# A change to a kernel

A Trainium2 kernel in Tile. Each change is traced through the code before it is run; then its result is given, and at the end why.

## The inputs

From the reference program:

~~~python
D_MODEL = 1024
BATCH = 1
SEQ = 256
DEPTH = 2
PLE_DIM = 256
HEAD_DIM = 64
DIFF_HEADS = 4
DIFF_QK = 2 * HEAD_DIM
DIFF_V = 2 * HEAD_DIM
FOX_HEADS = 4
FOX_DIM = HEAD_DIM
RET_HEADS = 4
RET_DIM = HEAD_DIM
WA = DIFF_HEADS * DIFF_V
WB = FOX_HEADS * FOX_DIM
WC = RET_HEADS * RET_DIM
MIX_WIDTH = WA + WB + WC
IN_SIZES = (DIFF_HEADS * DIFF_QK, DIFF_HEADS * DIFF_QK, WA, WB, WB, WB, FOX_HEADS, WC, WC, WC, WC)
IN_COLS = sum(IN_SIZES)
Q_BLOCK = 128
RET_CHUNK = 128
RET_THETA = 10000.0
D_FF_DENSE = 2816
N_EXPERTS = 8
TOP_K = 2
D_FF_EXPERT = 3584
N_DENSE = (DEPTH + 1) // 2
N_MOE = DEPTH // 2
EPS = 1e-6
NEG_INF = -1e30
kernel_name = "hymba_diff_fox_retnet_moe_trunk"
_drawn_inputs = setup_inputs
def setup_inputs(seed: int = 0) -> dict:
    key = jax.random.key(seed)
    ks = jax.random.split(key, 26)
    f32 = jnp.float32
    def nrm(k, shape, scale):
        return jax.random.normal(k, shape, f32) * scale
    def gain(k, shape):
        return 1.0 + 0.05 * jax.random.normal(k, shape, f32)
    return {
        "x": nrm(ks[0], (BATCH, SEQ, D_MODEL), 1.0),
        "p": nrm(ks[1], (DEPTH, BATCH, SEQ, PLE_DIM), 1.0),
        "norm_mix": gain(ks[2], (DEPTH, D_MODEL)),
        "w_in": nrm(ks[3], (DEPTH, D_MODEL, IN_COLS), D_MODEL ** -0.5),
        "b_forget": 3.0 + 0.5 * jax.random.normal(ks[4], (DEPTH, FOX_HEADS), f32),
        "lambda_q1": nrm(ks[5], (DEPTH, HEAD_DIM), 0.1),
        "lambda_k1": nrm(ks[6], (DEPTH, HEAD_DIM), 0.1),
        "lambda_q2": nrm(ks[7], (DEPTH, HEAD_DIM), 0.1),
        "lambda_k2": nrm(ks[8], (DEPTH, HEAD_DIM), 0.1),
        "diff_subln": gain(ks[9], (DEPTH, DIFF_V)),
        "ret_gn": gain(ks[10], (DEPTH, WC)),
        "w_out": nrm(ks[11], (DEPTH, MIX_WIDTH, D_MODEL), MIX_WIDTH ** -0.5),
        "norm_ffn": gain(ks[12], (DEPTH, D_MODEL)),
        "dense_w_gate": nrm(ks[13], (N_DENSE, D_MODEL, D_FF_DENSE), D_MODEL ** -0.5),
        "dense_w_up": nrm(ks[14], (N_DENSE, D_MODEL, D_FF_DENSE), D_MODEL ** -0.5),
        "dense_w_down": nrm(ks[15], (N_DENSE, D_FF_DENSE, D_MODEL), D_FF_DENSE ** -0.5),
        "router": nrm(ks[16], (N_MOE, D_MODEL, N_EXPERTS), D_MODEL ** -0.5),
        "moe_w_gate": nrm(ks[17], (N_MOE, N_EXPERTS, D_MODEL, D_FF_EXPERT), D_MODEL ** -0.5),
        "moe_w_up": nrm(ks[18], (N_MOE, N_EXPERTS, D_MODEL, D_FF_EXPERT), D_MODEL ** -0.5),
        "moe_w_down": nrm(ks[19], (N_MOE, N_EXPERTS, D_FF_EXPERT, D_MODEL), D_FF_EXPERT ** -0.5),
        "ple_norm": gain(ks[20], (DEPTH, D_MODEL)),
        "ple_gate": nrm(ks[21], (DEPTH, D_MODEL, D_MODEL), D_MODEL ** -0.5),
        "ple_proj": nrm(ks[22], (DEPTH, PLE_DIM, D_MODEL), PLE_DIM ** -0.5),
        "final_norm": gain(ks[23], (D_MODEL,)),
    }
def setup_inputs(seed=0):
    import zlib
    import numpy as np
    out = dict(_drawn_inputs(seed))
    spreads = {}
    factors = {'ple_norm': 4.411}
    for name, (base, spread) in spreads.items():
        noise = np.random.default_rng([zlib.crc32(name.encode()), seed]).standard_normal(out[name].shape)
        drawn = base * np.exp(spread * noise) if base else spread * noise
        out[name] = __import__('jax').numpy.asarray(drawn.astype(out[name].dtype))
    for name, factor in factors.items():
        out[name] = (out[name] * factor).astype(out[name].dtype)
    return out
~~~

## The kernel

This version passes the check below. Parts that the changes do not touch are left out, as marked.

~~~python
import math
from contextlib import ExitStack, nullcontext
import numpy as np
import concourse.bass as bass
import concourse.tile as tile
from concourse import mybir
from concourse.bass import ds
from concourse._compat import with_exitstack
FT = mybir.dt.float32
FR = mybir.dt.float32r
I32 = mybir.dt.int32
AF = mybir.ActivationFunctionType
OP = mybir.AluOpType
PSUM = bass.MemoryType.PSUM
D = 1024
S = 256
NT = 2
KD = D // 128
DEPTH = 2
PLE = 256
FD = 2816
FE = 3584
NE = 8
N1 = NE - 1
CAP = 128
PCAP = 64
NPACK = 3
ORDER = (0, 6, 5, 1, 4, 3, 2)
EPS = 1e-6
NEG = -1e30
QA, KA, VA, QB, KB, VB, FB, QC, KC, VC, GC, END = 0, 512, 1024, 1536, 1792, 2048, 2304, 2308, 2564, 2820, 3076, 3332
_WIDTHS = [("ident", 128), ("mask", 384), ("tri", 128), ("cos", 256), ("sin", 256), ("decay", 4 * 256),
           ("slots", 128), ("below", 64), ("crow", 3), ("experts", 8), ("slots2", 128),
           ("base", NT * (NE - 1)), ("tok", NT)]
_AT = {}
# ... lines 36 to 39 left out
NCONST = _n
WMAX = 8 * 260
def _constants():
    c = np.zeros((128, NCONST), np.float32)
    def put(name, a):
        lo, hi = _AT[name]
        c[:, lo:hi] = np.asarray(a, np.float64).reshape(128, hi - lo)
# ... lines 47 to 57 left out
    for t in range(NT):
        for w, sc in ((0, 1.0), (1, 0.125)):
            r = slice(t * 128, (t + 1) * 128)
            cs[:, t, w, :32] = cs[:, t, w, 32:] = co[r] * sc
            sn[:, t, w, :32] = -si[r] * sc
            sn[:, t, w, 32:] = si[r] * sc
    put("cos", cs)
    put("sin", sn)
# ... lines 66 to 80 left out
    put("base", np.broadcast_to(np.tile(np.arange(NE - 1) * 128 + 1, NT), (128, NT * (NE - 1))))
# ... lines 82 to 84 left out
def hymba_trunk(ctx: ExitStack, tc: tile.TileContext, A: dict, out: bass.AP, stop=None, dump=None):
    nc = tc.nc
    V, G, ACT, PE = nc.vector, nc.gpsimd, nc.scalar, nc.tensor
    pool = lambda name, bufs=1, **k: ctx.enter_context(tc.tile_pool(name=name, bufs=bufs, **k))
    scoped = lambda name, bufs=1, side="left": tc.tile_pool(name=name, bufs=bufs, side=side, reuse_waits="tile")
# ... lines 90 to 94 left out
    def mmtile():
        return psum.tile([128, 512], FT, name="mm", tag="mm")
    def aux():
        return psum.tile([128, 512], FT, name="aux", tag="aux")
    h = cp.tile([128, NT, D], FT, name="h")
    ident = cp.tile([128, 128], FT, name="ident")
    mhalf = cp.tile([128, 8], FT, name="mhalf")
    G.memset(mhalf, -0.5)
    ones = cp.tile([128, 128], FT, name="ones")
    G.memset(ones, 1.0)
    C = {}
    def load(t, src):
        nc.sync.dma_start(t, src)
        return t
    def const(name, p):
        lo, hi = _AT[name]
        C[name] = load(p.tile([128, hi - lo], FT, name="c_" + name), A["consts"][:, lo:hi])
        return C[name]
    def bcast(row, n, p, name, **k):
        return load(p.tile([128, n], FT, name=name, **k),
                    bass.AP(tensor=row.tensor, offset=row.offset, ap=[[0, 128], [1, n]]))
    HALF = (slice(0, 512), slice(512, 1024))
    def load_x(t):
        for n in range(2):
            load(h[:, t, HALF[n]], A["x"][0, t * 128:(t + 1) * 128, HALF[n]])
    g_row = gp.tile([128, D], FT, name="gain")
# ... lines 121 to 127 left out
    class Ring:
        def __init__(self, p, raw, parts):
            self.p, self.parts = p, parts
            self.pools = [[p, raw, 0]]
        def widen(self, p, raw):
            self.pools.append([p, raw, round(raw * min(q[2] / q[1] for q in self.pools))])
        def buffer(self, at=None):
            q = min(self.pools, key=lambda q: (q[2] + 1) / q[1]) if at is None else self.pools[at]
            q[2] += 1
            return q[0].tile([128, WMAX], FT, name="raw", tag="raw", bufs=q[1])
        def fetch(self, src, nk, n, pieces=1, at=None):
            r = self.buffer(at)
            v = r[:, :nk * n].rearrange("p (k n) -> p k n", k=nk)
            w = src.rearrange("(k p) n -> p k n", p=128)
            for j in range(pieces):
                k = slice(j * nk // pieces, (j + 1) * nk // pieces)
                load(v[:, k], w[:, k])
            return v, nk, n
        def unit(self, src, nk=None, n=None, scale=None, pieces=1, halves=2, at=None):
            v, nk, n = self.fetch(src, nk, n, pieces, at) if not isinstance(src, tuple) else src
            m = nk // halves
            his, los = (self.p.tile([128, WMAX], FR, name=z, tag=z, bufs=self.parts)[:, :nk * n]
# ... lines 150 to 166 left out
    def mm(o, a, b, start, stop):
        return PE.matmul(o, a, b, start=start, stop=stop, skip_group_check=True)
# ... lines 169 to 181 left out
    def tok_mm(o, x, ks, unit, n0, n, t, start, stop):
        r = slice(t * 128, (t + 1) * 128)
        return steps(o, unit, ks, lambda w, j: w[:, j, n0:n0 + n], x, r, True, start, stop)
    def col_mm(o, x, ks, unit, c0, start, stop):
        steps(o, unit, ks, lambda w, j: w[:, j, c0:c0 + 128], x, slice(0, S), False, start, stop)
    def split(hi, lo, src):
        ins = ACT.copy(hi, src)
        V.tensor_tensor(lo, src, hi.bitcast(FT), op=OP.subtract)
        return ins
    def rsqrt_mean(ss, n, scale=1.0):
        v = small.tile([128, 8], FT, name="rs_v")
        r = small.tile([128, 8], FT, name="rs_r")
        G.tensor_scalar(v[:, :n], ss, scale, EPS, op0=OP.mult, op1=OP.add)
        G.tensor_tensor(r[:, :n], v[:, :n], mhalf[:, :n], op=OP.pow)
        return r
    sums = {}
    def squares(t, c):
        ss = small.tile([128, 1], FT, name="rms_ss", bufs=8)
        sq = work.tile([128, 512], FT, name="sq")
        ACT.activation(sq[:, :c.stop - c.start], h[:, t, c], AF.Square, accum_out=ss)
        if t in sums:
            tot = small.tile([128, 1], FT, name="rms_tot")
            G.tensor_tensor(tot, sums[t], ss, op=OP.add)
            ss = tot
        sums[t] = ss
    def add_h(t, c, a, scale=None):
        if scale is None:
            V.tensor_tensor(h[:, t, c], h[:, t, c], a, op=OP.add)
        else:
            V.scalar_tensor_tensor(h[:, t, c], a, scale, h[:, t, c], op0=OP.mult, op1=OP.add)
        squares(t, c)
    def rms_scale(t):
        return rsqrt_mean(sums.pop(t), 1, 1.0 / D)[:, :1]
    def scale_row(r, p):
        ps = aux()
        for t in range(NT):
            mm(ps[:, t * 128:(t + 1) * 128], r[t].to_broadcast([128, 128]), ident, True, True)
        row = p.tile([128, S], FT, name="scale_row", bufs=1)
        ACT.copy(row, ps[:, :S])
        return row
    def turn(src, x, t, k0=0, n=4):
        ps = aux()
        for j in range(n):
            PE.transpose(ps[:, j * 128:(j + 1) * 128], src[:, j * 128:(j + 1) * 128], ident)
        v = ps[:, :n * 128].rearrange("p (k n) -> p k n", k=n)
        r = slice(t * 128, (t + 1) * 128)
        return split(x[0][:, k0:k0 + n, r], x[1][:, k0:k0 + n, r], v)
    def gain(row):
        return bcast(row, D, gp, "gain")
    def new_x(p):
        xh = p.tile([128, KD, S], FR, name="xh", tag="xh")
        xl = p.tile([128, KD, S], FR, name="xl", tag="xl")
        return xh, xl
    def rows_turned(p, xnp, g):
        x = new_x(p)
        for t in range(NT):
            xn = xnp.tile([128, D], FT, name="xn", tag="xn")
            for n in range(2):
                V.tensor_tensor(xn[:, HALF[n]], h[:, t, HALF[n]], g[n] if isinstance(g, list) else g[:, HALF[n]],
                                op=OP.mult)
                turn(xn[:, HALF[n]], x, t, 4 * n)
        return x, [rms_scale(t) for t in range(NT)]
    KS = (4, 6, 0, 2)
    def mixer(i, ring, xp, xnp, mp, wk, first=None):
# ... lines 246 to 250 left out
        K = {}
# ... lines 252 to 268 left out
        def constants(c0):
            if c0 == QC:
                if i == 0:
                    const("tri", cp)
                K["crow"] = const("crow", mp)
                K["cos"], K["sin"] = const("cos", mp), const("sin", mp)
                K["mask"] = const("mask", mp)
                K["decay"] = const("decay", mp)
            elif c0 == VC:
                K["rgn"] = bcast(A["ret_gn"][i], 256, mp, "rgn")
                diff_lambda()
        def col_half(c0, o, half):
            u = ring.unit(win[:, c0 + half * 256:c0 + half * 256 + 256], 8, 256)
            for j in range(2):
                ps = mmtile()
                col_mm(ps[:, :S], x, range(8), u, j * 128, True, True)
                V.tensor_tensor(o[:, 2 * half + j], ps[:, :S], r_row, op=OP.mult)
        otok = [xnp.tile([128, D], FT, name="xn", tag="xn") for t in range(NT)]
        PARTS = ((0, 128, slice(0, 128), slice(0, 128)), (128, 384, slice(128, 256), slice(0, 256)))
        def scores_pair(q, k, extra=None):
            pss = [aux() for j in range(2)]
            for n, (a, b, qs, ks) in enumerate(PARTS):
                for j in range(2):
                    mm(pss[j][:, a:b], q(j)[:, qs], k(j)[:, ks], n == 0, extra is None)
            if extra is not None:
                for a, b, qs, ks in PARTS:
                    for j in range(2):
                        mm(pss[j][:, a:b], extra(j)[0][:, qs], extra(j)[1][:, ks], False, True)
            return pss
        def softmax_head(ps, s):
            nz = wk.tile([128, 384], FT, name="nz")
            nm = small.tile([128, 2], FT, name="nm")
            for j, (a, b) in enumerate(((0, 128), (128, 384))):
                V.tensor_tensor_reduce(nz[:, a:b], ps[:, a:b], K["mask"][:, a:b], scale=-0.125, scalar=3e38,
                                       op0=OP.add, op1=OP.min, accum_out=nm[:, j:j + 1])
            e = wk.tile([128, 384], FT, name="e", bufs=6)
            for j, (a, b) in enumerate(((0, 128), (128, 384))):
                ACT.activation(e[:, a:b], nz[:, a:b], AF.Exp, bias=nm[:, j:j + 1], scale=-1.0,
                               accum_out=s[:, j:j + 1])
            return e
        def turn_w(w):
            ps = aux()
            for j in range(3):
                PE.transpose(ps[:, j * 128:(j + 1) * 128], w[:, j * 128:(j + 1) * 128], ident)
            wt = wk.tile([128, 384], FT, name="wt")
            ACT.copy(wt, ps[:, :384])
            return wt
        def av(o, wt, v, c0, n):
            c = slice(c0, c0 + n)
            mm(o[:, 0], wt[:, :128], v[:, 0, c], True, True)
            mm(o[:, 1], wt[:, 128:256], v[:, 0, c], True, False)
            mm(o[:, 1], wt[:, 256:], v[:, 1, c], False, True)
        va = mp.tile([128, NT, 512], FT, name="va")
        qa = mp.tile([128, 4, S], FT, name="qa")
        ka = mp.tile([128, 4, S], FT, name="ka")
        def diff_lambda():
            lq = mp.tile([128, 4, 64], FT, name="lq")
# ... lines 326 to 330 left out
            ls = small.tile([128, 2], FT, name="ls")
            le = small.tile([128, 2], FT, name="le")
            nlam = mp.tile([128, 1], FT, name="nlam")
            lj = wk.tile([128, 64], FT, name="lj", bufs=1)
# ... lines 335 to 340 left out
        def diff_scores(p):
            s = small.tile([128, 4], FT, name="ds")
            r = [slice(64 * j, 64 * j + 64) for j in range(2)]
            pss = scores_pair(lambda j: qa[r[j], p], lambda j: ka[r[j], p])
            es = [softmax_head(pss[j], s[:, 2 * j:2 * j + 2]) for j in range(2)]
            V.reciprocal(s, s)
# ... lines 347 to 353 left out
        def diff_out(p):
# ... lines 355 to 358 left out
            ss = small.tile([128, 2], FT, name="dss")
            for t in range(NT):
                sq = wk.tile([128, 128], FT, name="sq", bufs=1)
# ... lines 362 to 366 left out
        vb = mp.tile([128, NT, 256], FT, name="vb")
        fb = mp.tile([128, NT, 4], FT, name="fb")
        qkb = mp.tile([128, 4, S], FT, name="qkb")
        def vb_evict(t, ps):
            ACT.activation(vb[:, t], ps[:, :256], AF.Copy, scale=r[t])
            V.scalar_tensor_tensor(fb[:, t], ps[:, 256:260], r[t], bf, op0=OP.mult, op1=OP.add)
        def fox_rows():
            fz = small.tile([128, NT, 4], FT, name="fz", bufs=1)
            fe = small.tile([128, NT, 4], FT, name="fe", bufs=1)
# ... lines 376 to 381 left out
            sp = wk.tile([128, 2, NT, 4, 32], FT, name="rot_a", bufs=1)
            G.memset(sp, 0.0)
            for z, sc in ((0, 8.0), (1, -8.0)):
                c = 2 - 2 * z
                V.tensor_scalar(sp[:, z, :, :, c:c + 2], fe[:, :, :, None].to_broadcast([128, NT, 4, 2]), sc, None,
                                op0=OP.mult)
            for z in range(2):
# ... lines 389 to 394 left out
                rh = wk.tile([128, S], FR, name="row_h", bufs=1)
                row = mp.tile([128, S], FR, name=f"row{z}")
                ACT.copy(rh, ps[:, :S])
                rt = wk.tile([128, S], FT, name="row_t", bufs=1)
# ... lines 399 to 401 left out
        def fox_scores(p):
            r = [slice(64 * j, 64 * j + 64) for j in range(2)]
            rr = [slice(32 * (2 * p + j), 32 * (2 * p + j) + 4) for j in range(2)]
            pss = scores_pair(lambda j: qkb[r[j], p], lambda j: qkb[r[j], 2 + p],
                              lambda j: (K["row", 0][rr[j]], K["row", 1][rr[j]]))
            for j in range(2):
                s = small.tile([128, 2], FT, name="fs", bufs=4)
                e = softmax_head(pss[j], s)
                V.reciprocal(s, s)
                K["e", 2 * p + j] = e, s
        def fox_out(hd):
            e, s = K.pop(("e", hd))
            wt = turn_w(e)
            ps = aux()
            o = ps[:, :128].rearrange("p (t n) -> p t n", t=NT)
            av(o, wt, vb, hd * 64, 64)
            for t in range(NT):
                V.tensor_scalar(otok[t][:, 512 + hd * 64:576 + hd * 64], o[:, t], s[:, t:t + 1], None, op0=OP.mult)
        qkc = mp.tile([128, 4, S], FT, name="qkc")
        vc = mp.tile([128, NT, 256], FT, name="vc")
        gc = mp.tile([128, NT, 256], FT, name="gc")
        oc = mp.tile([128, NT * 4, 64], FT, name="oc")
        def rotate(t, ps):
# ... lines 425 to 427 left out
            a = wk.tile([128, 2, 4, 64], FT, name="rot_a", bufs=1)
            b = wk.tile([128, 2, 4, 64], FT, name="rot_b", bufs=1)
# ... lines 430 to 440 left out
        def ret_scores(hd):
            dec = K["decay"].rearrange("p (h n) -> p h n", h=4)
            r = slice(64 * (hd % 2), 64 * (hd % 2) + 64)
            q, k = qkc[r, hd // 2], qkc[r, 2 + hd // 2]
            ps = aux()
            mm(ps[:, :256], k[:, :128], q, True, True)
            mm(ps[:, 256:384], k[:, 128:], q[:, 128:], True, True)
            at = wk.tile([128, 384], FT, name="at", bufs=4)
            V.tensor_tensor(at[:, :256], ps[:, :256], dec[:, hd], op=OP.mult)
            V.tensor_tensor(at[:, 256:], ps[:, 256:384], dec[:, hd, :128], op=OP.mult)
            K["at", hd] = at
        def ret_out():
# ... lines 453 to 457 left out
            mu = small.tile([128, 8], FT, name="mu", bufs=1)
# ... lines 459 to 461 left out
            sq = wk.tile([128, 2, 4, 64], FT, name="rot_b", bufs=1).rearrange("p w h d -> p (w h) d")
            ACT.activation(sq, oc, AF.Square)
            va8 = small.tile([128, 8], FT, name="va8", bufs=1)
# ... lines 465 to 470 left out
        def gc_evict(t, ps):
            ACT.activation(gc[:, t], ps[:, :256], AF.Silu, scale=r[t])
# ... lines 473 to 479 left out
        fox_scores(0)
        tok_chunks((VC, 256, lambda t, ps: V.tensor_scalar(vc[:, t], ps[:, :256], r[t], None, op0=OP.mult)))
        fox_scores(1)
        col_half(QA, qa, 0)
# ... lines 484 to 494 left out
        col_half(KA, ka, 1)
        tok_chunks((VA, 512, lambda t, ps: ACT.activation(va[:, t], ps, AF.Copy, scale=r[t])))
        diff_scores(2)
        diff_out(0)
# ... lines 499 to 502 left out
        def turn_o(k):
            for t in range(NT):
                turn(otok[t][:, k * 128:(k + 2) * 128], ox, t, k, 2)
# ... lines 506 to 515 left out
    def project_out(i, ring, ox, after=None, before=None):
# ... lines 517 to 529 left out
    def ple_turned(i, p):
        pt = p.tile([128, NT, 2 * PLE], FT, name="ptok", tag="xn")[:, :, :PLE]
        for t in range(NT):
            load(pt[:, t], A["p"][i, 0, t * 128:(t + 1) * 128, :])
        px = p.tile([128, 2, 2, S], FR, name="px", tag="xn")
        px = px[:, 0], px[:, 1]
        for t in range(NT):
            turn(pt[:, t], px, t, 0, 2)
        return px
    def ple_part(pp, px, u, t, n):
        ps = mmtile()
        last = tok_mm(ps, px, range(2), u, n * 512, 512, t, True, True)
        ACT.copy(pp[:, t, HALF[n]], ps)
        return last
    def ple_rows(pp, px, u):
        for t in range(NT):
            for n in range(2):
                ple_part(pp, px, u, t, n)
    def ple_gate(i, ring, at=None):
        g = load(small.tile([128, KD], FT, name="gcol", bufs=2), A["ple_norm"][i].rearrange("(k p) -> p k", p=128))
        w = A["ple_gate"][i]
        raws = [[ring.fetch(w[kk * 512:(kk + 1) * 512, n * 512:(n + 1) * 512], 4, 512, at=at)
                 for kk in range(2)] for n in range(2)]
        return lambda n, kk: ring.unit(raws[n][kk], scale=g[:, 4 * kk:4 * kk + 4])
    def ple(xp, pp, wk, gate, done=None):
        x = new_x(xp)
# ... lines 556 to 568 left out
        for n in range(2):
            if n > 0:
                us = [gate(n, kk) for kk in range(2)]
            for t in range(NT):
                w = 256 if done and n == t == 1 else 512
                for c0 in range(n * 512, (n + 1) * 512, w):
# ... lines 575 to 578 left out
                    sg = wk.tile([128, 512], FT, name="ple_sg")[:, :w]
# ... lines 580 to 584 left out
    def dense(ring, xp, xnp, fp, between):
# ... lines 586 to 590 left out
        NF = FD // 256
        prev = None
        def down(f, hx):
            u = ring.unit(wd[f * 256:(f + 1) * 256, :], 2, D)
            for t in range(NT):
                for n in range(2):
                    tok_mm(y[t][n], hx, range(2), u, n * 512, 512, t, f == 0, f == NF - 1)
                    if f == NF - 1:
                        add_h(t, HALF[n], y[t][n], r[t])
        for f in range(NF):
# ... lines 601 to 603 left out
            hx = (fp.tile([128, 2, S], FR, name="hh"), fp.tile([128, 2, S], FR, name="hl"))
# ... lines 605 to 612 left out
            for j in range(2):
                sg = fp.tile([128, S], FT, name="sg")
# ... lines 615 to 629 left out
    def routing(ring, ep, logits, g, below, experts, base, tok, fill):
        below = below.rearrange("p (e j) -> p e j", e=NE)
        xrow = ring.buffer()[:, :NT * D].rearrange("p (t d) -> p t d", t=NT)
        lg = ep.tile([128, NT, NE], FT, name="lg", bufs=1)
        rank = ep.tile([128, NT, NE], FT, name="rank", bufs=1)
        sel = ep.tile([128, NT, NE], FT, name="sel", bufs=1)
        gate = ep.tile([128, NT, NE], FT, name="gate", bufs=1)
        slot = ep.tile([128, NT, NE], FT, name="slot", bufs=1)
        s1 = ep.tile([128, 4], FT, name="s1", bufs=1)
        rs = ep.tile([128, NT], FT, name="rs", bufs=1)
        def row(t, n):
            V.tensor_tensor(xrow[:, t, HALF[n]], h[:, t, HALF[n]], g[:, HALF[n]], op=OP.mult)
        for t in range(NT):
            l = lg[:, t]
            V.tensor_copy(l, logits[t][:, :NE])
            G.tensor_copy(rs[:, t:t + 1], rms_scale(t))
            cmp = ep.tile([128, 2, NE, NE], FT, name="cmp", bufs=2)
# ... lines 647 to 660 left out
        xd = dp.tile([S, D], FT, name="xd")
        rsd = dp.tile([S, 1], FT, name="rsd")
        listed = dp.tile([NE * 128 + S, 1], I32, name="listed")
        nobody = ep.tile([128, NE + NT], I32, name="nobody", bufs=1)
        G.memset(nobody, 0)
        G.dma_start(listed.rearrange("(p k) o -> p (k o)", p=128), nobody)
        for t in range(NT):
            G.dma_start(xd[t * 128:(t + 1) * 128, :], xrow[:, t])
            G.dma_start(rsd[t * 128:(t + 1) * 128, :], rs[:, t:t + 1])
        ps = aux()
# ... lines 671 to 679 left out
        def gates():
            for t in range(NT):
                V.tensor_scalar(lg[:, t], lg[:, t], rs[:, t:t + 1], None, op0=OP.mult)
                V.tensor_reduce(s1[:, t:t + 1], lg[:, t], axis=mybir.AxisListType.X, op=OP.max, negate=True)
                ex = ep.tile([128, NE], FT, name="ex", bufs=2)
                ACT.activation(ex, lg[:, t], AF.Exp, bias=s1[:, t:t + 1])
                V.scalar_tensor_tensor(ex, ex, 1.0, sel[:, t], op0=OP.mult, op1=OP.mult,
                                       accum_out=s1[:, 2 + t:3 + t])
                V.reciprocal(s1[:, 2 + t:3 + t], s1[:, 2 + t:3 + t])
                V.tensor_scalar(gate[:, t], ex, s1[:, 2 + t:3 + t], None, op0=OP.mult)
            in_places(gate, gate_at)
        cnt = ps[:, 2 * NE:3 * NE]
        key = ep.tile([128, NE], FT, name="key", bufs=1)
        who = ep.tile([128, N1, N1], FT, name="who", bufs=1)
        hot = ep.tile([128, N1, N1], FT, name="hot_at", bufs=1)
        place = ep.tile([128, N1], FT, name="place", bufs=1)
        who_f = ep.tile([1, N1], FT, name="who_f", bufs=1)
        who_i = ep.tile([1, N1], I32, name="who_i", bufs=1)
        slot_at = ep.tile([128, NT, N1], FT, name="slot_at", bufs=1)
        gate_at = ep.tile([128, NT, N1], FT, name="gate_at", bufs=1)
        caps = ep.tile([128, NE], FT, name="caps", bufs=1)
        cmax = ep.tile([128, 1], FT, name="cmax", bufs=1)
        cmax_i = ep.tile([1, 1], I32, name="cmax_i", bufs=1)
        sq = [128, N1, N1]
        counts = ep.tile([128, NE], FT, name="counts", bufs=1)
        code = ep.tile([128, NT, N1], FT, name="code", bufs=1)
        dest = ep.tile([128, 2, NT], FT, name="dest", bufs=1)
        none = ep.tile([128, 2, NT], FT, name="none", bufs=1)
        dest_i = ep.tile([128, 2, NT], I32, name="dest_i", bufs=1)
        tok_i = ep.tile([128, NT], I32, name="tok_i", bufs=1)
        rows_i = ep.tile([128, N1], I32, name="rows_i", bufs=1)
        V.tensor_copy(counts, cnt)
        def in_places(src, dst):
            for t in range(NT):
                V.tensor_tensor(who, hot, src[:, t, None, 1:].to_broadcast(sq), op=OP.mult)
                V.tensor_reduce(dst[:, t], who, axis=mybir.AxisListType.X, op=OP.add)
        def places():
            V.scalar_tensor_tensor(key, counts, float(NE), experts, op0=OP.mult, op1=OP.add)
            V.tensor_tensor(who, key[:, 1:, None].to_broadcast(sq), key[:, None, 1:].to_broadcast(sq), op=OP.is_gt)
            V.tensor_reduce(place, who, axis=mybir.AxisListType.X, op=OP.add)
            V.tensor_tensor(hot, place[:, None, :].to_broadcast(sq), experts[:, :N1, None].to_broadcast(sq),
                            op=OP.is_equal)
            V.tensor_tensor(who[0:1], hot[0:1], experts[0:1, None, 1:].to_broadcast([1, N1, N1]), op=OP.mult)
            V.tensor_reduce(who_f, who[0:1], axis=mybir.AxisListType.X, op=OP.add)
            V.tensor_copy(who_i, who_f)
            in_places(slot, slot_at)
            V.memset(caps[:, :1], 0.0)
            V.tensor_scalar(caps[:, 1:], place, float(NPACK), float(PCAP - CAP), op0=OP.is_lt, op1=OP.mult)
            V.tensor_tensor(key, counts, caps, op=OP.subtract)
            V.tensor_reduce(cmax, key, axis=mybir.AxisListType.X, op=OP.max)
            V.tensor_copy(cmax_i, cmax[0:1])
            list_rows()
        def list_rows():
            for c, cap in ((slice(0, NPACK), PCAP), (slice(NPACK, N1), CAP)):
                V.tensor_scalar(code[:, :, c], slot_at[:, :, c], float(cap), None, op0=OP.is_lt)
            V.scalar_tensor_tensor(code, slot_at, -0.5, code, op0=OP.is_gt, op1=OP.mult)
# ... lines 736 to 750 left out
            for p0 in range(0, 128, PCAP):
                for j in range(NPACK):
                    G.dma_start(rows_i[p0:p0 + PCAP, j:j + 1], listed[j * 128:j * 128 + PCAP, :])
        return xrow, slot, gate, rs, cmax_i, gates, places, who_i, slot_at, gate_at, caps, xd, rsd, rows_i
    def moe(ring, ep, slots, slots2, experts, routed, ready, before_end):
        xrow, slot, gate, rs, cmax_i, gates, places, who_i, slot_at, gate_at, caps, xd, rsd, rows_i = routed
        wg, wu, wd = A["moe_w_gate"][0], A["moe_w_up"][0], A["moe_w_down"][0]
        def rows(w, e, r0, n, c):
            if isinstance(e, int):
                return w[e, r0:r0 + n, c]
            return w[ds(e, 1), r0:r0 + n, c].rearrange("o r c -> (o r) c")
        todo = []
        def step():
            if todo:
                todo.pop(0)()
        class Job:
            at = None
            def __init__(self, e, col, gcol, xrow):
                self.e, self.col, self.gcol, self.xrow = e, col, gcol, xrow
                self.y = None
            def tiles(self):
                self.pe = ep.tile([128, NT, 128], FT, name="pe")
                self.pt = ep.tile([128, NT, 128], FR, name="pt")
                self.rs = ep.tile([128, 1], FT, name="rs_slot")
            def choose(self, names):
                for t in range(NT):
                    V.tensor_scalar(self.pe[:, t], names, self.col(t), None, op0=OP.is_equal)
            def gathered(self, ps, at, k, n):
                for t in range(NT):
                    mm(ps[:, at:at + n], self.xrow[:, t, k * 128:(k + 1) * 128], self.pe[:, t, :n], t == 0, t == NT - 1)
            def back(self):
                ps = aux()
                for t in range(NT):
                    PE.transpose(ps[:, t * 128:(t + 1) * 128], self.pe[:, t], ident)
                ACT.copy(self.pt, ps[:, :256].rearrange("p (t n) -> p t n", t=NT))
            def scales(self):
                ps = aux()
                for t in range(NT):
                    mm(ps[:, :1], self.pe[:, t], rs[:, t:t + 1], t == 0, t == NT - 1)
                ACT.copy(self.rs, ps[:, :1])
            def prepare(self):
                self.tiles()
                xh, xl = (ep.tile([128, KD, 128], FR, name="xgh"), ep.tile([128, KD, 128], FR, name="xgl"))
                self.x = xh, xl
                def gather(k0):
                    ps = aux()
                    for j in range(4):
                        self.gathered(ps, j * 128, k0 + j, 128)
                    split(xh[:, k0:k0 + 4], xl[:, k0:k0 + 4], ps.rearrange("p (k n) -> p k n", k=4))
                return [lambda: self.choose(slots), lambda: gather(0), lambda: gather(4), self.scales, self.back]
            def unit(self, src, nk, n, pieces=1):
                return ring.unit(src, nk, n, pieces=pieces, halves=1, at=self.at)
            def passes(self, os, x, ks, unit, start, stop):
                ks = list(ks)
                (wh,), (wl,) = unit
                for z, (w, xs) in enumerate(((wh, x), (wl, x[:1]))):
                    for n, o in enumerate(os):
                        q = [(y[:, k], w[:, j, n * 512:(n + 1) * 512]) for j, k in enumerate(ks) for y in xs]
                        for i, (a, b) in enumerate(q):
                            mm(o, a, b, start and z == i == 0, stop and z == 1 and i == len(q) - 1)
            def up(self, part, c0, n):
                w = (wg, wu)[part]
                ps = [mmtile() for z in range(n // 512)]
                nk = 2048 // n
                for k in range(0, KD, nk):
                    u = (ready.pop(0) if ready else
                         self.unit(rows(w, self.e(), k * 128, nk * 128, slice(c0, c0 + n)), nk, n))
                    self.passes(ps, self.x, range(k, k + nk), u, k == 0, k == KD - nk)
                    step()
                return ps
            def gate_out(self, ps, n):
                self.sg = ep.tile([128, 1024], FT, name="sg", bufs=1)
                for z in range(n // 512):
                    ACT.activation(self.sg[:, HALF[z]], ps[z], AF.Silu, scale=self.rs)
            def up_out(self, ps, n):
                for z in range(n // 512):
                    V.scalar_tensor_tensor(self.sg[:, HALF[z]], ps[z], self.rs, self.sg[:, HALF[z]], op0=OP.mult,
                                           op1=OP.mult)
                return self.sg
            def turn(self, sg, n):
                ps = [aux() for z in range(n // 512)]
                for j in range(n // 128):
                    PE.transpose(ps[j // 4][:, j % 4 * 128:j % 4 * 128 + 128], sg[:, j * 128:(j + 1) * 128], ident)
                return ps
            def hidden(self, ps, n):
                hx = (ep.tile([128, 8, 128], FR, name="hxh", bufs=1), ep.tile([128, 8, 128], FR, name="hxl", bufs=1))
                for z in range(n // 512):
                    k = slice(4 * z, 4 * z + 4)
                    split(hx[0][:, k], hx[1][:, k], ps[z].rearrange("p (k n) -> p k n", k=4))
                return hx
            def down_units(self, c0, n, pieces):
                return [self.unit(rows(wd, self.e(), r, 256, slice(0, D)), 2, D, pieces)
                        for r in range(c0, c0 + n, 256)]
            def down(self, c0, hx, us):
                if c0 == 0:
                    self.y = [aux() for n in range(2)]
                for i, u in enumerate(us):
                    self.passes(self.y, hx, range(2 * i, 2 * i + 2), u, c0 == i == 0,
                           c0 + (i + 1) * 256 == FE)
                if c0 + len(us) * 256 == FE:
                    self.scatter()
            def scatter(self):
                yx = (ep.tile([128, D], FR, name="yxh", tag="hxh", bufs=1),
                      ep.tile([128, D], FR, name="yxl", tag="hxl", bufs=1))
                for n in range(2):
                    split(yx[0][:, HALF[n]], yx[1][:, HALF[n]], self.y[n])
                def add(t, n):
                    ps = aux()
                    for z in range(2):
                        mm(ps, self.pt[:, t], yx[z][:, HALF[n]], z == 0, z == 1)
                    V.scalar_tensor_tensor(h[:, t, HALF[n]], ps, self.gcol(t), h[:, t, HALF[n]], op0=OP.mult,
                                           op1=OP.add)
                for t in range(NT):
                    for n in range(2):
                        todo.append(lambda t=t, n=n: add(t, n))
        class Late(Job):
            at = 0
        class Listed(Job):
            names, n = slots, 128
            def __init__(self, j):
                super().__init__(lambda: es[j], lambda t: slot_at[:, t, j:j + 1], lambda t: gate_at[:, t, j:j + 1], None)
                self.j = j
            def fetch(self):
                self.tiles()
                self.xg = gp.tile([128, D], FT, name="gain")
                for n, o, src in ((self.n, self.xg, xd), (128, self.rs, rsd)):
                    G.indirect_dma_start(o[:n], None, src[:, :],
                                         bass.IndirectOffsetOnAxis(ap=rows_i[:n, self.j:self.j + 1], axis=0))
            def turned(self, ps, at, k):
                PE.transpose(ps[:, at:at + self.n], self.xg[:self.n, k * 128:(k + 1) * 128], ident[:self.n, :self.n])
            def prepare(self):
                xh, xl = (ep.tile([128, KD, 128], FR, name="xgh"), ep.tile([128, KD, 128], FR, name="xgl"))
                self.x = xh, xl
                def turn(k0):
                    ps = aux()
                    for j in range(4):
                        self.turned(ps, j * 128, k0 + j)
                    split(xh[:, k0:k0 + 4], xl[:, k0:k0 + 4], ps.rearrange("p (k n) -> p k n", k=4))
                return [lambda: self.choose(self.names), lambda: turn(0), lambda: turn(4), self.back]
        class Halves(Listed):
            names, n = slots2, PCAP
            def prepare(self):
                self.x = ep.tile([128, KD, PCAP], FT, name="xgp", tag="xgh")
                def turn():
                    ps = aux()
                    for k in range(KD):
                        self.turned(ps, k * PCAP, k)
                    ACT.copy(self.x, ps.rearrange("p (k n) -> p k n", k=KD))
                return [lambda: self.choose(self.names), turn, self.back]
            def unit(self, src, nk, n, pieces=1):
                return self.early.pop(0) if self.early else ring.fetch(src, nk, n, pieces)[0]
            early = ()
            def begin(self, n):
                self.early = [ring.fetch(rows((wg, wu)[i % 2], self.e(), i // 2 * 256, 256, slice(0, 1024)), 2, 1024,
                                         at=1)[0] for i in range(n)]
            def passes(self, os, x, ks, w, start, stop):
                for n, o in enumerate(os):
                    for j, k in enumerate(ks):
                        r = slice(j % 2 * PCAP, (j % 2 + 1) * PCAP)
                        mm(o[r], x[:, k], w[:, j, n * 512:(n + 1) * 512], start and j < 2, stop and j >= len(ks) - 2)
            def up(self, part, c0, n):
                if part == 0:
                    self.out = [mmtile() for z in range(n // 512)]
                nk = 2048 // n
                for k in range(part * KD // 2, (part + 1) * KD // 2, nk):
                    c = slice(c0, c0 + n)
                    us = [self.unit(rows(w, self.e(), k * 128, nk * 128, c), nk, n) for w in (wg, wu)]
                    for z, o in enumerate(self.out):
                        for j in range(nk):
                            for q, w in enumerate(us):
                                mm(o[q * PCAP:(q + 1) * PCAP], self.x[:, k + j], w[:, j, HALF[z]], k + j == 0,
                                   k + j == KD - 1)
                    step()
                    step()
                return self.out
            def gate_out(self, ps, n):
                pass
            def up_out(self, ps, n):
                sg = ep.tile([128, 1024], FT, name="sg", bufs=1)
                for z in range(n // 512):
                    if z == 0:
                        V.tensor_scalar(sg[:, HALF[z]], ps[z], self.rs, None, op0=OP.mult)
                    else:
                        ACT.activation(sg[:, HALF[z]], ps[z], AF.Copy, scale=self.rs)
                return sg
            def hidden(self, ps, n):
                hx = ep.tile([128, 8, PCAP], FT, name="hxp", tag="hxh", bufs=1)
                vs = [p.rearrange("p (k n) -> p k n", k=4) for p in ps]
                for z, v in enumerate(vs):
                    ACT.activation(hx[:, 4 * z:4 * z + 4], v[:, :, :PCAP], AF.Silu)
                for z, v in enumerate(vs):
                    k = slice(4 * z, 4 * z + 4)
                    V.tensor_tensor(hx[:, k], hx[:, k], v[:, :, PCAP:], op=OP.mult)
                return hx
        CUTS = [(c, min(1024, FE - c)) for c in range(0, FE, 1024)]
        def run(jobs, between=None, ready=False, later=()):
            if not ready:
                steps = jobs[0].prepare()
                for s in steps[:-1]:
                    s()
                todo.append(steps[-1])
            if between:
                between()
            line = [*jobs, *later]
            cuts = [(job, i) for job in range(len(jobs)) for i in range(len(CUTS))]
            back = None
            for cut in cuts + [None]:
                if cut:
                    job, (c0, n) = jobs[cut[0]], CUTS[cut[1]]
                    pg = job.up(0, c0, n)
                if back:
                    pt = back[0].turn(back[3], back[2])
                if cut:
                    pu = job.up(1, c0, n)
                    with tc.issue_after(ring.split[0].ins):
                        job.gate_out(pg, n)
                if back:
                    with tc.issue_after(ring.split[0].ins), tc.issue_after(ring.split[1].ins):
                        hx = back[0].hidden(pt, back[2])
                    us = back[0].down_units(back[1], back[2], 1 if cut else 2)
                if cut:
                    with tc.issue_after(ring.split[1].ins) if cut != cuts[-1] else nullcontext():
                        side = job.up_out(pu, n)
                if back:
                    back[0].down(back[1], hx, us)
                if cut:
                    back = (job, c0, n, side)
                    if cut[1] == 1 and cut[0] + 1 < len(line):
                        todo.extend(line[cut[0] + 1].prepare())
                        if cut[0] + 2 < len(line):
                            todo.append(line[cut[0] + 2].fetch)
            while todo:
                step()
        ei = ep.tile([128, 1], FT, name="ei", bufs=1)
        hot = ep.tile([128, NE], FT, name="hot", bufs=1)
        se = ep.tile([128, NT, 2], FT, name="se", bufs=1)
        def overflow():
            V.memset(ei, 0.0)
            n_max = nc.values_load(cmax_i[0:1, 0:1], min_val=0, max_val=S + CAP - PCAP)
            with tc.If(n_max > CAP):
                xrow = ring.buffer(2)[:, :NT * D].rearrange("p (t d) -> p t d", t=NT)
                for t in range(NT):
                    load(xrow[:, t], xd[t * 128:(t + 1) * 128, :])
                for t in range(NT):
                    V.tensor_tensor(slot[:, t], slot[:, t], caps, op=OP.subtract)
                with tc.For_i(0, NE, 1) as e:
                    V.tensor_scalar(hot, experts, ei, None, op0=OP.is_equal)
                    V.tensor_scalar(ei, ei, 1.0, None, op0=OP.add)
                    for t in range(NT):
                        for z, src in ((0, slot), (1, gate)):
                            hj = ep.tile([128, NE], FT, name="hj", bufs=2)
                            V.scalar_tensor_tensor(hj, hot, 1.0, src[:, t], op0=OP.mult, op1=OP.mult,
                                                   accum_out=se[:, t, z:z + 1])
                    for s0 in range(CAP, S + CAP - PCAP, 128):
                        sc = ep.tile([128, NT], FT, name="sc", bufs=2)
                        V.tensor_scalar(sc, se[:, :, 0], float(-s0), None, op0=OP.add)
                        pass
        es = {}
        def know():
            places()
            jobs[1].fetch()
            for j in ORDER:
                es[j] = nc.values_load(who_i[0:1, j:j + 1], engines=(mybir.EngineType.SP,), min_val=1,
                                       max_val=NE - 1)
        def between():
            todo.append(know)
            todo.append(gates)
        jobs = ([Job(lambda: 0, lambda t: slot[:, t, 0:1], lambda t: gate[:, t, 0:1], xrow)]
                + [(Halves if j < NPACK else Listed)(j) for j in ORDER])
        run(jobs[:1], between, later=jobs[1:2])
        jobs[1].begin(7)
        halves = ring.split
        overflow()
        ring.split = halves
        run(jobs[1:], jobs[2].fetch, ready=True)
        before_end()
    def store():
        for t in range(NT):
            nc.sync.dma_start(out[0, t * 128:(t + 1) * 128, :], h[:, t])
    ring = Ring(pool("ring"), 4, 3)
    stack = ctx.enter_context(ExitStack())
    load_x(1)
    first = ring.fetch(A["w_in"][0][:, VB:VB + 260], 8, 260, 2)
    for t in range(NT):
        for n in range(2):
            squares(t, HALF[n])
    def scaled_router():
        g = gain(A["norm_ffn"][1])
        rt = load(cp.tile([128, KD, NE], FT, name="router"), A["router"][0].rearrange("(k p) e -> p k e", p=128))
        gc = load(small.tile([128, KD], FT, name="gcol", bufs=2), A["norm_ffn"][1].rearrange("(k p) -> p k", p=128))
        V.tensor_tensor(rt, rt, gc[:, :, None].to_broadcast([128, KD, NE]), op=OP.mult)
        return g, rt
    with scoped("xt", 2, "right") as xp, scoped("xn", 2, "right") as xnp:
        with scoped("mix0") as mp, scoped("mixw0", 2) as wk:
            ox = mixer(0, ring, xp, xnp, mp, wk, first)
            project_out(0, ring, ox)
        if stop == "mix0":
            return store()
        with scoped("ffn", 2) as fp, scoped("ple0") as pl:
            pp = pl.tile([128, NT, D], FT, name="pp")
            dense(ring, xp, xnp, fp, lambda: ple_rows(pp, ple_turned(0, xnp), ring.unit(A["ple_proj"][0], 2, D)))
            gate = ple_gate(0, ring)
            if stop == "ffn0":
                return store()
            ple(xp, pp, fp, gate)
            if stop == "ple0":
                return store()
        with scoped("mix1") as mp, scoped("mixw1", 2) as wk:
            ox = mixer(1, ring, xp, xnp, mp, wk)
            hT = g1 = rg = None
            def prepare_route():
                nonlocal hT, g1, rg
                hT = xp.tile([128, KD, S], FT, name="hT", tag="xh")
                g1, rg = scaled_router()
            logits = [None, None]
            def turn_h(t, n):
                ps = aux()
                for j in range(4):
                    k = 4 * n + j
                    PE.transpose(ps[:, j * 128:(j + 1) * 128], h[:, t, k * 128:(k + 1) * 128], ident)
                r = slice(t * 128, (t + 1) * 128)
                return ACT.copy(hT[:, 4 * n:4 * n + 4, r], ps.rearrange("p (k n) -> p k n", k=4))
            def score(t, n):
                if n == 0:
                    logits[t] = aux()
                for k in range(4 * n, 4 * n + 4):
                    mm(logits[t][:, :NE], hT[:, k, t * 128:(t + 1) * 128], rg[:, k], k == 0, k == KD - 1)
            def after(t, n):
                if (t, n) != (1, 1):
                    turn_h(t, n)
                if (t, n) == (1, 0):
                    score(0, 0)
                    score(0, 1)
            project_out(1, ring, ox, after, prepare_route)
        if stop == "mix1":
            return store()
        rp = stack.enter_context(scoped("ringB"))
        pl = stack.enter_context(scoped("ple1"))
        ring.widen(rp, 7)
        slots, below, experts, slots2, base, tok = [
            const(n, pl) for n in ("slots", "below", "experts", "slots2", "base", "tok")]
        pp = pl.tile([128, NT, D], FT, name="pp")
        with tc.high_priority(60):
            px = ple_turned(1, xnp)
        unit = ring.unit(A["ple_proj"][1], 2, D)
        first = ring.unit(A["moe_w_gate"][0, 0, :256, :1024], 2, 1024, halves=1)
        with tc.issue_after(ple_part(pp, px, unit, 0, 0).ins):
            turned = turn_h(1, 1)
            score(1, 0)
            score(1, 1)
        def fill():
            ple_part(pp, px, unit, 0, 1)
            ple_part(pp, px, unit, 1, 0)
            ple_part(pp, px, unit, 1, 1)
        routed = routing(ring, pl, logits, g1, below, experts, base, tok, fill)
    gates = []
    with scoped("moe", 2, "right") as ep, scoped("ringC", 1, "right") as rc:
        ring.widen(rc, 1)
        moe(ring, ep, slots, slots2, experts, routed, [first], lambda: gates.append(ple_gate(1, ring, 1)))
    if stop == "moe":
        return store()
    with scoped("xt1", 1, "right") as xp, scoped("xn1", 2, "right") as xnp:
        g = gain(A["final_norm"])
        o = [xnp.tile([128, D], FT, name="xn", tag="xn") for t in range(NT)]
        def finish(t, n):
            if n == 0:
                V.tensor_tensor(o[t][:, HALF[0]], h[:, t, HALF[0]], g[:, HALF[0]], op=OP.mult)
                return
            r = rms_scale(t)
            ACT.activation(o[t][:, HALF[0]], o[t][:, HALF[0]], AF.Copy, scale=r)
            V.scalar_tensor_tensor(o[t][:, HALF[1]], h[:, t, HALF[1]], r, g[:, HALF[1]], op0=OP.mult,
                                   op1=OP.mult)
            for z in range(2):
                nc.sync.dma_start(out[0, t * 128:(t + 1) * 128, HALF[z]], o[t][:, HALF[z]])
        ple(xp, pp, xnp, gates[0], finish)
    stack.close()
_INS = ['x', 'p', 'norm_mix', 'w_in', 'b_forget', 'lambda_q1', 'lambda_k1', 'lambda_q2', 'lambda_k2', 'diff_subln',
        'ret_gn', 'w_out', 'norm_ffn', 'dense_w_gate', 'dense_w_up', 'dense_w_down', 'router', 'moe_w_gate',
        'moe_w_up', 'moe_w_down', 'ple_norm', 'ple_gate', 'ple_proj', 'final_norm']
_OUTS = [((1, S, D), 'float32')]
def kernel(**inputs):
    import concourse.bacc as _bacc
    from concourse.bass_utils import run_bass_kernel_spmd as _run
    nc = _bacc.Bacc("TRN2", target_bir_lowering=False, num_devices=1)
    arrays, aps = {}, {}
    for name in _INS + ["consts"]:
        a = _constants() if name == "consts" else np.ascontiguousarray(inputs[name])
        arrays[f"in_{name}_dram"] = a
        aps[name] = nc.dram_tensor(f"in_{name}_dram", a.shape, mybir.dt.from_np(a.dtype), kind="ExternalInput").ap()
    shape, dtype = _OUTS[0]
    o = nc.dram_tensor("out_0_dram", shape, mybir.dt.from_np(np.dtype(dtype)), kind="ExternalOutput").ap()
    with tile.TileContext(nc) as tc:
        hymba_trunk(tc, aps, o)
    r = _run(nc, [arrays], core_ids=[0])
    return r.results[0]["out_0_dram"]
~~~

## The check

Each version is built for the chip and then run in the instruction-level simulator with its race detector on. The run must end, and the outputs must be finite and agree with the reference within bounds. A version can fail by a data race, a semaphore race, a deadlock, NaN or inf, wrong values, a read of memory that it has not written, or a refusal by the build. The simulator fills memory that was never written with NaN and refuses most reads of bytes that still belong to an earlier tile. Tile gives a tile its slot at its first write; tiles of one tag take their slots in the order in which the code first writes them, while other ready work may be reordered; a deadlock over slots is found when the kernel is built.

## Change 1, to the kernel above

~~~diff
--- before.py
+++ after.py
@@ -988,7 +988,7 @@
             V.memset(ei, 0.0)
             n_max = nc.values_load(cmax_i[0:1, 0:1], min_val=0, max_val=S + CAP - PCAP)
             with tc.If(n_max > CAP):
-                xrow = ring.buffer(2)[:, :NT * D].rearrange("p (t d) -> p t d", t=NT)
+                xrow = ring.buffer(1)[:, :NT * D].rearrange("p (t d) -> p t d", t=NT)
                 for t in range(NT):
                     load(xrow[:, t], xd[t * 128:(t + 1) * 128, :])
                 for t in range(NT):
@@ -1004,7 +1004,7 @@
                     for s0 in range(CAP, S + CAP - PCAP, 128):
                         sc = ep.tile([128, NT], FT, name="sc", bufs=2)
                         V.tensor_scalar(sc, se[:, :, 0], float(-s0), None, op0=OP.add)
-                        pass
+                        run([Late(lambda: e, lambda t: sc[:, t:t + 1], lambda t: se[:, t, 1:2], xrow)])
         es = {}
         def know():
             places()
@@ -1018,7 +1018,7 @@
         jobs = ([Job(lambda: 0, lambda t: slot[:, t, 0:1], lambda t: gate[:, t, 0:1], xrow)]
                 + [(Halves if j < NPACK else Listed)(j) for j in ORDER])
         run(jobs[:1], between, later=jobs[1:2])
-        jobs[1].begin(7)
+        jobs[1].begin(3)
         halves = ring.split
         overflow()
         ring.split = halves
~~~

### Trace

1. The diff, hunk by hunk.
 - Hunk 1: overflow's `xrow` comes from `ring.buffer(1)`, not `ring.buffer(2)`. That is pool 1 (`ringB`, 7 slots of tag "raw") instead of pool 2 (`ringC`, 1 slot).
 - Hunk 2: `pass` becomes `run([Late(...)])` inside `tc.For_i(0, NE, 1)` inside `tc.If(n_max > CAP)`. It touches ep tags pe, pt, rs_slot, xgh, xgl, sg, hxh and hxl, PSUM tags mm and aux, ring pool 0, and `h`.
 - Hunk 3: `jobs[1].begin(7)` becomes `begin(3)`, so three pool 1 raw tiles are prefetched.

2. Hunk 1, pool 1 slots. Can `xrow` starve?
 - Job 0's raw tiles are all read by its own steps before `run(jobs[:1], ...)` returns; `while todo: step()` drains the rest.
 - `begin(3)` uses `at=1` and holds 3 of 7 slots until after the If. `xrow` is a fourth, so three remain.
 - With begin(7) this placement would have waited on tiles read only after the If. The third hunk removes that.
 - Shape: NT*D = 2048 elements, and WMAX = 2080. It fits, and no pool grows.

3. Who writes `xrow`? `load(xrow[:, t], xd[...])` for t = 0 and 1 covers both halves before the loop. `xd` is written in routing by `G.dma_start(xd[...], xrow[:, t])`. The source is defined.

4. Hunk 3: do the early weights match what `up` asks for?
 - `begin` gives i=0: wg rows 0–255; i=1: wu rows 0–255; i=2: wg rows 256–511.
 - `Halves.up` at part 0, n=1024, nk=2, pops wg k=0 and wu k=0, then wg k=2. For wu k=2 `early` is empty, so `ring.fetch(src, nk, n, pieces)[0]` loads wu rows 256–511.
 - Part 1 fetches the remaining four. The order agrees, and shapes are [128, 2, 1024] either way.

5. Hunk 2, names. `Late` has `at = 0`; `self.e()` returns the loop value, not an int, so `rows` takes `w[ds(e, 1), ...]`, with e from 0 to 7 in an 8-expert tensor. `ready` in `Job.up` is moe's list `[first]`, one element, popped by job 0's first unit; Late cannot consume it. s0 runs over 128 and 256, and each `run` finishes tracing before `sc` is rebound.

6. Do ep slots suffice while jobs[1] waits?
 - `know` called `jobs[1].fetch()`, and jobs[1]'s prepare ran as job 0's `later`. So pe, pt, rs_slot and xgh each hold job 0's tile and jobs[1]'s, in a two-buffer pool.
 - Job 0's are dead after its scatter adds drain. Late takes that slot.
 - `jobs[2].fetch` is traced only in the later run, after Late's tiles die, and slots come from a free pool; it does not need jobs[1]'s live slot.
 - sg, hxh and hxl have one buffer, free after job 0.

7. Can raw slots or parts jam with only pool 0?
 - A Late cut with n=1024 takes 8 up units, then 4 down units; 4 raw slots.
 - Raw tile 5 waits for the split of raw 1, which needs its DMA and a free parts slot.
 - The down list holds four units against three parts: the fourth split waits for unit 0's matmuls. Those need hx, whose `hidden` is traced before `down_units`. `up_out` may sit behind the fourth split, but unit 0's matmuls do not need `up_out` of that cut.
 - Job 0 has the same dependency shape, so no cycle appears. The body of `unit` is left out.

8. PSUM: Late holds two mm tiles per part and `y` as two aux tiles, plus transient ones, in job 0's pattern. jobs[1] has no PSUM tile live here: its turn and back have been copied out. PE writes fp32 and ACT or V reads, so engines are legal.

9. Scheduling edges: `tc.issue_after(ring.split[0].ins)` in the Late run follows `unit` calls in the same body, so the edge stays inside the loop. `ring.split = halves` restores job 0's instructions before the run of `jobs[1:]`, whose first job, a Halves job, never calls `Ring.unit`. No edge reaches from outside into the loop.

10. Counters: one Late adds 3*8+4+14 = 42 to pool 0's count, and two runs are traced: 84. Later default fetches therefore lean on pools 1 and 2. Those later fetches and their readers keep the same order, so a slot wait of theirs points to an earlier reader. This costs time, not correctness. `ple_gate(1, ring, 1)` needs 4 of 7 slots.

11. Does the branch run? Top-2 of 256 tokens over 8 experts averages 64 each. n_max > 128 needs an expert above 128, or one of the three lightest of seven above 64. Random router weights make that unlikely; if taken, the added code performs the missing experts' work, which `pass` skipped.

12. Weighing. No certain fault was found. The riskiest new access is `xrow` in `ringB` beside prefetched tiles, closed by `jobs[1].begin(3)`. What remains is build behaviour of a large dynamic loop (registers, slots), which printed lines do not show failing. The forecast is a pass.

Verdict before the run: it passes the check (chance of passing: 80 in 100).

### Result

The version deadlocked.

~~~text
DeadlockException: Deadlock detected!
Tile gain_8377 (needed by I-8380, InstDMACopy from kernel.py::877) is waiting for a slot of tag 'gain' (without tag= or offset=, a tile's tag is its name) of pool 'gains' (bufs=1); all of that tag's slots are held by gain_8156.
Tile xgh_6338 (needed by I-6305, BassTileConditionalBlock from kernel.py::990) is waiting for a slot of tag 'xgh' (without tag= or offset=, a tile's tag is its name) of pool 'moe' (bufs=2); only 1 of that tag's slots is held (by xgp_5792), but this control-flow block can't start until as many are free as its body uses.
If the tiles on a line above must be live at the same time, raise bufs= for their tag or give some of them another tag.
  line 1142, in kernel: with tile.TileContext(nc) as tc:
~~~

## Trying a fix

The message's second line carries the fault. The block at kernel.py::990, `tc.If(n_max > CAP)`, needs two free `xgh` slots of pool `moe` (bufs=2), and `xgp_5792` holds one. That tile is the `self.x` of `jobs[1]`, a Halves job prepared as job 0's `later` and read only after `overflow()`. `range(CAP, S + CAP - PCAP, 128)` gives 128 and 256, so the added `run([Late(...)])` is traced twice, and each `prepare` makes a new `xgh`; 1 + 2 exceeds 2. Step 6 counted one Late. Tags `pt` and `rs_slot` have the same arithmetic, since `jobs[1]` keeps both for later. The `gain` line is a fetch queued behind `gain_8156`. A repair must hold the body to one slot per tag. A third buffer costs 4 KiB for `xgh` alone; one Late, reused by both passes, needs none.

~~~diff
--- before.py
+++ after.py
@@ -768,5 +768,5 @@
             def __init__(self, e, col, gcol, xrow):
                 self.e, self.col, self.gcol, self.xrow = e, col, gcol, xrow
-                self.y = None
+                self.y = self.x = None
             def tiles(self):
                 self.pe = ep.tile([128, NT, 128], FT, name="pe")
@@ -790,7 +790,8 @@
                 ACT.copy(self.rs, ps[:, :1])
             def prepare(self):
-                self.tiles()
-                xh, xl = (ep.tile([128, KD, 128], FR, name="xgh"), ep.tile([128, KD, 128], FR, name="xgl"))
-                self.x = xh, xl
+                if self.x is None:
+                    self.tiles()
+                    self.x = (ep.tile([128, KD, 128], FR, name="xgh"), ep.tile([128, KD, 128], FR, name="xgl"))
+                xh, xl = self.x
                 def gather(k0):
                     ps = aux()
@@ -1002,8 +1003,9 @@
                             V.scalar_tensor_tensor(hj, hot, 1.0, src[:, t], op0=OP.mult, op1=OP.mult,
                                                    accum_out=se[:, t, z:z + 1])
+                    late = Late(lambda: e, lambda t: sc[:, t:t + 1], lambda t: se[:, t, 1:2], xrow)
                     for s0 in range(CAP, S + CAP - PCAP, 128):
                         sc = ep.tile([128, NT], FT, name="sc", bufs=2)
                         V.tensor_scalar(sc, se[:, :, 0], float(-s0), None, op0=OP.add)
-                        run([Late(lambda: e, lambda t: sc[:, t:t + 1], lambda t: se[:, t, 1:2], xrow)])
+                        run([late])
         es = {}
         def know():
~~~

Both passes now share one tile each of `pe`, `pt`, `rs_slot`, `xgh` and `xgl`, so beside the tiles of `jobs[1]` no tag passes two. The lambda reads the current `sc`, and each run drains `todo` before the tiles are rewritten, so every rewrite follows its earlier readers. No space is added. What remains is a tag that the first fault hid, likely raw or the split parts, or the register use of the loop; these weigh less than the closed fault. Chance of passing: 77 in 100.

The patched version passed the check.

The run confirms that the build gets past the block with one shared Late and that the outputs agree; the patched version was not run on a chip. If step 11's estimate holds, the branch was not taken, and its sums went untested. The patch cures the fault and keeps all three hunks; in return, each rewrite of a shared tile in the second pass must wait for that tile's readers in the first. "One slot per tag" is too strict: `sc` and raw still use several; `xgh`, `pt` and `rs_slot` needed it.

## Why change 1 failed

The message states the deciding rule: a control-flow block starts only when as many slots of a tag are free as its body uses. A tile that is written before the block and whose readers are held behind it cannot free its slot first, so such a wait is circular. Before the change the loop body held `pass` in place of the Late runs and made no tile of these tags, so the live tiles of `jobs[1]` did no harm.

On a chip. The build stops while the instructions are being ordered, so no program exists and nothing reaches a chip.

The trace in hindsight. Step 6 went wrong: "Job 0's are dead after its scatter adds drain. Late takes that slot." It assumed that a tile inside the block obtains its slot singly, as in straight code. Step 5 had already noted that s0 takes 128 and 256, and step 10 that "two runs are traced", doubling 42 to 84 raw fetches. The same doubling was never applied to the tags of `Job.prepare`.

The need for all slots at once is the message's rule, but the printed `tc.If` around the unrolled loop was the place to ask. Step 12 called unprinted build behaviour the remaining risk, "which printed lines do not show failing", although these counts were printed.

To carry over. When work is added inside a Tile control-flow block, count each tag's tiles over every Python-unrolled pass of the body, cap that count at bufs (the patched body still makes 84 raw tiles for four slots), add the tiles live across the block that the body does not use, and compare the sum with bufs, because the block waits for all its slots before starting.
